# A change to a kernel

A Trainium2 kernel in raw Bass. Each change is traced through the code before it is run; then its result is given, and at the end why.

## The inputs

From the reference program:

~~~python
D_MODEL = 1024
BATCH = 1
SEQ = 512
DEPTH = 1
F32 = jnp.float32
EPS = 1e-6
MEM_LEN = 256
GRID_W = 64
CONV_W = 3
ML_HEADS = 4
ML_HEAD_DIM = 128
ML_WIDTH = ML_HEADS * ML_HEAD_DIM
ML_CHUNK = 64
NA_HEADS = 8
NA_HEAD_DIM = 64
NA_WIDTH = NA_HEADS * NA_HEAD_DIM
NA_WIN_ROWS_MAX = 8
NA_WIN_COLS = 16
XA_HEADS = 4
XA_HEAD_DIM = 128
XA_WIDTH = XA_HEADS * XA_HEAD_DIM
N_BRANCHES = 3
D_FF = 2816
IN_SPLITS = (ML_WIDTH, ML_WIDTH, ML_WIDTH, ML_WIDTH, 4 * ML_HEADS, 3 * NA_WIDTH, XA_WIDTH, N_BRANCHES * D_MODEL)
IN_WIDTH = sum(IN_SPLITS)
NEG_INIT = -1e30
DEPTH_2 = 2
N_A = DEPTH_2 // 2
N_B = DEPTH_2 - N_A
N_HEADS = 16
HEAD_DIM = D_MODEL // N_HEADS
Q_BLOCK = 128
_drawn_inputs = setup_inputs
def setup_inputs(seed=0):
    out = dict(first_inputs(seed))
    for name, value in second_inputs(seed + 1).items():
        if name != "x":
            out[name + "_2"] = value
    return out
def setup_inputs(seed=0):
    import zlib
    import numpy as np
    out = dict(_drawn_inputs(seed))
    spreads = {}
    factors = {'b_ml_igate': 8.0,
     'b_ml_conv': 7.156,
     'ml_norm_g': 2.826,
     'na_rpb': 5.397,
     'mem_norm_g': 8.0,
     'b_merge_gate': 8.0,
     'b_ffn_conv': 4.186,
     'attn_norm_2': 3.394,
     'ffn_norm_2': 5.395,
     'kv_norm_2': 28.728,
     'k_norm_2': 32.707,
     'q_norm_2': 27.253}
    for name, (base, spread) in spreads.items():
        noise = np.random.default_rng([zlib.crc32(name.encode()), seed]).standard_normal(out[name].shape)
        drawn = base * np.exp(spread * noise) if base else spread * noise
        out[name] = __import__('jax').numpy.asarray(drawn.astype(out[name].dtype))
    for name, factor in factors.items():
        out[name] = (out[name] * factor).astype(out[name].dtype)
    return out
~~~

## The kernel

This version passes the check below. Parts that the changes do not touch are left out, as marked.

~~~python
import numpy as np
import concourse.bass as bass
from concourse import mybir
F32 = mybir.dt.float32
F32R = mybir.dt.float32r
ALU = mybir.AluOpType
ACT = mybir.ActivationFunctionType
AX = mybir.AxisListType
P = 128
D = 1024
KB = D // P
S = 512
# ... lines 13 to 17 left out
NSLOT = 4
LO_PARTS = 4
UW = KB * P
EPS = 1e-6
NEG = -1e30
ML_H, XA_H, FA_PAIRS, NA_PAIRS = 4, 4, 8, 4
# ... lines 24 to 82 left out
    if _prev is not None and _prev[0] in ("memv", "nav", "mlv"):
# ... lines 84 to 99 left out
U, O = {}, {}
# ... lines 101 to 103 left out
    U[_n], O[_n] = _u, _o
# ... lines 105 to 107 left out
FA_LAST = FA_PAIRS - 1
# ... lines 109 to 111 left out
FA_PARTS = (((3, 0),), ((2, 0),), ((1, 0), (0, 2 * P)))
FA_N = (4 * P, 3 * P, 3 * P)
FA_G = len(FA_PARTS)
_o = O["fa"] + FA_L * FA_PAIRS
for _n, _nu, _no in (("bout", 8, 8), ("up2", 44, 44), ("down2", 24, 8)):
    U[_n], O[_n] = _u, _o
# ... lines 118 to 122 left out
def two_blocks(nc, A, out):
# ... lines 124 to 132 left out
    HB = fixed("HB", [P, 24])
# ... lines 134 to 146 left out
    WH = fixed("WH", [P, NSLOT, UW], F32R)
    WL = fixed("WL", [P, NSLOT, UW], F32R)
# ... lines 149 to 156 left out
    ONES = fixed("ONES", [P, P])
# ... lines 158 to 203 left out
    AHL = at("AHL", 0, [P, KB, 2, S], F32R)
    AH, AL = AHL[:, :, 0, :], AHL[:, :, 1, :]
# ... lines 206 to 208 left out
    FG = at("FG", 44, [P, 2, S])
    FX = at("FX", 48, [P, 2, S])
    FP = at("FP", 52, [P, 2, S])
    CB = at("CB", 56, [P, 2, 2, S])
    FY = at("FY", 64, [P, KB, S])
    FC = at("FC", 80, [16, 3, S])
    CD = at("CD", 86, [P, 2, 2, P])
    bank = [nc.alloc_psum_tensor(f"bank{b}", [P, S], F32) for b in range(8)]
    LB = bank[0:2]
    SB = bank[2:4]
    TRB = bank[4:6]
    OB = bank[6:8]
    NB = bank[7]
# ... lines 222 to 224 left out
    raw_full = [sem(f"raw_full{s}") for s in range(NSLOT)]
    hi_ready, lo_ready, unit_done = sem("hi_ready"), sem("lo_ready"), sem("unit_done")
    lin_free = sem("lin_free")
# ... lines 228 to 247 left out
    fgate_dve, fgate_act, fc_out = sem("fgate_dve"), sem("fgate_act"), sem("fc_out")
    cb_in = [sem("cb_in0"), sem("cb_in1")]
    q_raw, q_sq, q_sum, q_rs, fg_ready = (
        sem(n) for n in ("q_raw", "q_sq", "q_sum", "q_rs", "fg_ready"))
    f_src, f_trs, f_v, f_g, f_epi = (sem(n) for n in ("f_src", "f_trs", "f_v", "f_g", "f_epi"))
    fs_full, fs_read, fp_exp, fp_ready, ft_full, ft_out, fpv, fo_free, fy = (
        sem(n) for n in ("fs_full", "fs_read", "fp_exp", "fp_ready", "ft_full", "ft_out", "fpv", "fo_free",
                         "fy"))
    f_mask = sem("f_mask")
    oh_ready, ol_ready = sem("oh_ready"), sem("ol_ready")
    out_done = sem("out_done")
    def col(name, n=0, rows=slice(0, P)):
        return PAR[rows, bass.ds(COL[name] + n, 1)]
    def turn_of(g, j):
        return slice(2 * (g % 2) + j, 2 * (g % 2) + j + 1)
    def half_of(t, g, j):
        return t[:, j, M * (g % 2):M * (g % 2) + M]
    HBANK = [bank[4][:, 0:3 * (P + 1)].rearrange("p (q e) -> p q e", e=P + 1),
             bank[5][:, 0:3 * (P + 1)].rearrange("p (q e) -> p q e", e=P + 1),
             bank[6][:, 0:2 * (P + 1)].rearrange("p (q e) -> p q e", e=P + 1)]
    def h_place(d, q):
        return (d, q) if q < 3 else (2, d)
    def h_den(d, q):
        return 3 * d + q if q < 3 else 6 + d
    def blk(t, n):
        return t[:, bass.ds(n, 1), :].rearrange("p o s -> p (o s)")
    def f_name(p, s):
        return ("k", "q")[s] if p < FA_LAST else ("q", "k")[s]
    def f_head(p, s):
# ... lines 277 to 283 stand in the diff
    block = nc.Block()
    block.__enter__()
    @block.sync
    def _(sp):
        def load(u0, j, i, per, src, width):
            s = (u0 + j) % NSLOT
            if u0 + j >= NSLOT:
                sp.wait_ge(lo_ready, i * per + (u0 + j - NSLOT + 1))
            sp.dma_start(RAW[:, s, 0:width], src).then_inc(raw_full[s], 16)
        def stream(name, w, iters, per):
            with sp.Fori(0, iters) as i:
                for j in range(per):
# ... lines 296 to 305 left out
        for u in range(NATT):
# ... lines 307 to 312 left out
            if UNITS[u] in BIAS_AFTER:
                p = BIAS_AFTER[UNITS[u]]
                if p == 0:
                    sp.wait_ge(unit_done, 8)
# ... lines 317 to 349 left out
        def round_(p):
            for j in range(4):
                if p < FA_PAIRS:
                    load(U["fa"], 4 * p + j, 0, 0, A["w_fa"][4 * p + j, :, :], UW)
                if p >= 1 and j == 2:
# ... lines 355 to 357 left out
                    if pp >= 2:
                        sp.wait_ge(fs_read, 2 * FA_G * (pp - 1))
# ... lines 360 to 363 left out
        stream("bout", A["w_bout"], 2, 4)
        stream("up2", A["w_up2"], 11, 4)
        stream_down("down2", A["w_down2"])
        for n in range(KB):
            sp.wait_ge(lin_free, O["down2"] + n + 3)
# ... lines 369 to 371 left out
    def _(pool):
        def lo(u0, j, i, per):
            s = (u0 + j) % NSLOT
            pool.wait_ge(hi_ready, i * per + (u0 + j + 1))
            for c in range(LO_PARTS):
                w = slice(c * UW // LO_PARTS, (c + 1) * UW // LO_PARTS)
                last = nc.gpsimd.tensor_tensor(WL[:, s, w], RAW[:, s, w], WH[:, s, w].bitcast(F32), ALU.subtract)
# ... lines 379 to 383 left out
        for t, v in ((ONES, 1.0), (BLK, 0.0), (IDN, 0.0), (LO, 1.0), (UP, 1.0), (EPSC, EPS), (ZERO, 0.0)):
# ... lines 385 to 440 left out
        def f_masks(pp, g):
# ... lines 442 to 444 left out
            else:
                pool.wait_ge(fs_read, 2 * FA_G * pp + 2 * g)
# ... lines 447 to 466 left out
    def _(act):
        A_ = nc.scalar.activation
        def hi(u0, j, i, per):
            if not isinstance(i, int) or u0 + j + i * per < NUNITS:
                s = (u0 + j) % NSLOT
                act.wait_ge(raw_full[s], i * (16 * per // NSLOT) + 16 * ((u0 + j) // NSLOT + 1))
                if u0 + j >= NSLOT:
                    act.wait_ge(unit_done, i * per + (u0 + j - NSLOT + 1))
                A_(WH[:, s, :], RAW[:, s, :], ACT.Copy).then_inc(hi_ready, 1)
        AHEAD = 3
        LN_EXP = "natural_log_exp_and_others"
        def split(src, n, name, g, dst, width=S):
# ... lines 479 to 482 left out
            A_(dst, src, ACT.Identity, scale=g).then_inc(sq_ready, 1)
        def rstd(name, dst, width, inv):
# ... lines 485 to 489 left out
            A_(dst, TE[:, 0:width], ACT.Exp, scale=-0.5).then_inc(r_ready, 1)
# ... lines 491 to 509 left out
        for t, (un, st) in enumerate(SLOTS):
# ... lines 511 to 559 left out
            if 1 in finishing(st):
# ... lines 561 to 566 left out
                A_(HS[:], HS[:], ACT.Ln, scale=1.0 / P, bias=EPSC[:, 0:1])
                act.drain()
                A_(HS[:], HS[:], ACT.Exp, scale=-0.5)
                act.drain()
                for q in range(TB):
                    last = A_(HQ[:, q, :], HQ[:, q, :], ACT.Copy, scale=HS[:, q:q + 1])
                last.then_inc(h_rs, 1)
            if un and un[0] in HALF:
                k = sum(1 for x in UNITS[:u] if x[0] in HALF)
                act.wait_ge(half_act, k + 1)
                if un[0] == "mlo":
                    A_(SO[:, un[1] % 2, :], TA[:], ACT.Tanh, scale=0.5).then_inc(y_arg, 1)
                elif un[0] == "mg":
                    q = un[1]
                    c = (2 - q % 3) * KB + q // 3
                    A_(EG[:, q, :], TA[:], ACT.Tanh, scale=0.5, bias=HB[:, c:c + 1])\
                        .then_inc(y_arg, 1)
                else:
                    A_(TA[:], TC[:], ACT.Tanh, scale=0.5).then_inc(y_arg, 1)
            if t == GATE_T + 1:
                act.wait_ge(gate_dve, 1)
                A_(GT[:, 2, :], GT[:, 2, :], ACT.Abs)
                act.drain()
                A_(GT[:, 2, :], GT[:, 2, :], ACT.Exp, scale=-1.0)
                act.drain()
                A_(GT[:, 2, :], GT[:, 2, :], ACT.Ln, bias=ONES[0:64, 0:1]).then_inc(gate_act, 1)
            if t == GATE_T + 4:
                act.wait_ge(gate_dve, 2)
                A_(GU[:, 1, :], GU[:, 1, :], ACT.Exp, scale=-1.0).then_inc(gate_act, 1)
                act.dma_start(gates_d[0, :, :], GU[:, 0, :]).then_inc(gates_out, 16)
            if st == ("end", 4, 3):
                act.wait_ge(y_done, ML_H)
                for n in range(8, 12):
                    A_(YH[:, n, :], Y[:, n, :], ACT.Identity, scale=col("mlg", n - 8)).then_inc(yh_ready, 1)
# ... lines 601 to 607 left out
        with act.Fori(1, 4) as i:
            for n in range(2):
                for b in range(3):
                    hi(UM, 6 * n + b + AHEAD, i, 12)
                    act.wait_ge(mg_arg, i * 6 + (3 * n + b - 5))
                    A_(TC[:] if b == 0 else TD[:] if b == 1 else TE[:], TA[:], ACT.Tanh, scale=0.5,
                       bias=HB[:, bass.ds(i * 2 + ((2 - b) * KB + n), 1)]).then_inc(mg_act, 1)
# ... lines 615 to 617 left out
        def residual(name, iters, per, outs, gain, last=False, unrolled=None, have=0):
            def body(i, at_end, after=None):
                for j in range(per):
# ... lines 621 to 624 left out
                    if (j + 1) % (per // outs) == 0:
                        n = j // (per // outs)
                        nn = i * outs + n
                        if not last:
                            act.wait_ge(lin_free, i * outs + (O[name] + n + 3))
                            act.wait_ge(split_ready, i * outs + (SPL[name] + n))
                            A_(blk(XH, nn), blk(X, nn), ACT.Identity, scale=col(gain, nn))
                            if name == "down0":
                                A_(TE[:], blk(X, nn), ACT.Square, scale=GE[:, bass.ds(nn, 1)])
# ... lines 634 to 637 left out
            else:
# ... lines 639 to 645 left out
                if name == "down0":
                    act.preload_act_table_set(LN_EXP)
                    act.wait_ge(fin_sum, 1)
                    A_(TD[:], bank[6][:], ACT.Ln, scale=1.0 / D, bias=EPSC[:, 1:2])
                    act.wait_ge(norm_sum, NORM[name] + 1)
                    act.drain()
                    A_(SS[:], TD[:], ACT.Exp, scale=-0.5)
# ... lines 653 to 665 left out
        with act.Fori(0, 2) as i:
            for n in range(4):
                for r in range(3):
                    hi(U["ain"], 3 * n + r + AHEAD, i, 12)
                act.wait_ge(a_ready, i * 4 + (n + 1))
                A_(blk(AH, i * 4 + n), TA[:], ACT.Copy).then_inc(ah_ready, 1)
        residual("aout", 2, 4, 4, "fg1")
        up("up1", 1, 11, ACT.Silu)
        def other_split(n):
            A_(AH[:, n, :], X[:, n, :], ACT.Identity, scale=col("ag1", n)).then_inc(ah_ready, 1)
        def during_down1(j):
            if j in (22, 23):
                act.wait_ge(unit_done, U["down1"] + j)
                for n in range(4) if j == 22 else range(4, KB - 1):
                    other_split(n)
# ... lines 681 to 686 stand in the diff
                act.wait_ge(unit_done, U["fa"] + 4 * FA_LAST + 2)
            A_(AH[:, n, :], FY[:, n, :], ACT.Copy).then_inc(oh_ready, 1)
        def squared(p, s):
            act.wait_ge(q_raw, 2 * p + s + 1)
            if 2 * p + s:
                act.wait_ge(q_sum, 2 * p + s)
            A_(SQ[:], f_head(p, s), ACT.Square).then_inc(q_sq, 1)
        def head_rstd(p, s):
            act.wait_ge(q_sum, 2 * p + s + 1)
            if 2 * p + s:
                act.wait_ge(f_epi, 2 * p + s)
            A_(TD[:], f_bank(p, f_name(p, s) + "s")[:], ACT.Ln, scale=1.0 / 64, bias=EPSC[:, 0:1])
            act.drain()
            A_(TD[:], TD[:], ACT.Exp, scale=-0.5).then_inc(q_rs, 1)
        def out_gate(p):
            g = FG[:, p % 2, :]
            act.wait_ge(f_g, p + 1)
            A_(g, g, ACT.Exp, scale=-1.0)
            act.drain()
            A_(g, g, ACT.Ln, bias=ONES[:, 0:1])
            act.drain()
            A_(g, g, ACT.Exp, scale=-1.0).then_inc(fg_ready, 1)
        def exps(pp, g):
            c = FA_G * pp + g
            for j in range(2):
                act.wait_ge(fs_read, 2 * c + j + 1)
                for n, (t, o) in enumerate(FA_PARTS[g]):
                    w, a = slice(o, o + P * (t + 1)), slice(2 * j + n, 2 * j + n + 1)
                    last = A_(FX[:, j, w], FX[:, j, w], ACT.Exp, scale=-1.0, bias=NX[:, a], accum_out=RS[:, a])
                last.then_inc(fp_exp, 1)
        def turned(pp, g):
            c = FA_G * pp + g
# ... lines 719 to 723 left out
        def round_(p):
            for s in range(4):
                if p < FA_PAIRS:
                    hi(U["fa"], 4 * p + s + AHEAD, 0, 0)
                elif s == 0:
                    hi(U["bout"], AHEAD, 0, 0)
                if p < FA_LAST and s >= 2:
                    head_rstd(p, s - 2)
                if p == FA_LAST and s == 2:
                    head_rstd(p, 0)
                if p == FA_PAIRS and s == 0:
                    head_rstd(FA_LAST, 1)
                    o_split(FA_LAST - 1)
                if p >= 1 and s < FA_G:
                    exps(p - 1, s)
                if p >= 1 and s == 0:
                    out_gate(p - 1)
# ... lines 741 to 753 stand in the diff
                    turned(p - 1, s)
                if p == FA_LAST and s >= 2:
# ... lines 756 to 762 stand in the diff
    @block.vector
    def _(dve):
        v = nc.vector
        def split(src, n, name, g, h, l, width=S, acc=SS):
            c = SPL[name] + n
            dve.wait_ge(sq_ready, c + 1)
            v.tensor_tensor(acc[:, 0:width], acc[:, 0:width], (SQ, TE)[c % 2][:, 0:width], ALU.add)
            v.scalar_tensor_tensor(out=l, in0=src, scalar=g, in1=h.bitcast(F32), op0=ALU.mult,
                                   op1=ALU.subtract).then_inc(split_ready, 1)
        dve.sem_inc(lin_free, 2)
        v.memset(SS[:], 0.0)
# ... lines 774 to 784 left out
        for n in range(KB):
            split(MEMT[:, n, :], n, "mem", col("mem_g", n), MH[:, n, :], ML[:, n, :], M, TD)
            dve.drain()
        def x_split(n):
            split(X[:, n, :], n, "x", col("mix_g", n), XH[:, n, :], XL[:, n, :])
# ... lines 790 to 792 left out
        def read_lin(ev, out_, in1, scalar=None):
            b = LB[LEV[ev] % 2]
# ... lines 795 to 802 left out
        def conv3(c, taps, n, bias, off):
            mid = 0 - off
            w = [col(x, n) for x in taps]
            if bias is not None:
                v.tensor_scalar(TC[:], c[:], w[mid], col(bias, n), ALU.mult, ALU.add)
# ... lines 808 to 810 left out
            for k in range(3):
# ... lines 812 to 815 left out
                if d < 0:
                    last = v.scalar_tensor_tensor(out=TC[:, -d:S], in0=c[:, 0:S + d], scalar=w[k],
                                                  in1=TC[:, -d:S], op0=ALU.mult, op1=ALU.add)
                else:
                    last = v.scalar_tensor_tensor(out=TC[:, 0:S - d], in0=c[:, d:S], scalar=w[k],
                                                  in1=TC[:, 0:S - d], op0=ALU.mult, op1=ALU.add)
            return last
        def head_out(h):
            dve.wait_ge(mpv_done, 4 * h + 4)
            for n, sl in ((0, slice(0, 3)), (1, slice(3, 6)), (2, slice(6, 8))):
# ... lines 826 to 829 left out
            for n, sl in ((0, slice(0, 3)), (1, slice(3, 6)), (2, slice(6, 8))):
# ... lines 831 to 839 left out
            for q in range(TB):
                b, n = h_place(1, q)
                c = h_den(1, q)
                last = v.scalar_tensor_tensor(out=HQ[:, q, :], in0=HBANK[b][:, n, 0:P], scalar=ND[:, c:c + 1],
                                              in1=HQ[:, q, :], op0=ALU.mult, op1=ALU.add)
            last.then_inc(nd_free, 1)
            dve.drain().then_inc(h_ready, 1)
        def branch(gates, b, bank_):
            v.scalar_tensor_tensor(out=gates[b], in0=gates[b], scalar=1.0, in1=bank_[:], op0=ALU.add, op1=ALU.mult)\
                .then_inc(lin_free, 1)
            dve.drain()
            if b == 1:
                v.tensor_tensor(gates[0], gates[0], gates[1], ALU.add)
# ... lines 853 to 856 left out
        for t, (un, st) in enumerate(SLOTS):
# ... lines 858 to 862 left out
            if st and st[0] in ("xa", "na"):
# ... lines 864 to 866 left out
                for j in range(2):
# ... lines 868 to 874 left out
                    v.tensor_tensor_reduce(out=half_of(SX, g, j), in0=SB[j][:, 0:M], in1=b, scale=1.0, scalar=NEG,
                                           op0=ALU.add, op1=ALU.max, accum_out=MX[:, turn_of(g, j)])\
# ... lines 877 to 883 left out
            for pk, pp, ps in done:
# ... lines 885 to 887 left out
                if pk == "xa":
                    v.tensor_copy(Y[:, 2 * pp, :], OB[0][:])
                    v.tensor_copy(Y[:, 2 * pp + 1, :], OB[1][:]).then_inc(o_free, 1)
                else:
                    v.tensor_copy(by_rows(Y[:, 4 + pp, :], False), by_rows(OB[0][:], True)).then_inc(o_free, 1)
# ... lines 893 to 919 left out
            if un:
                kind, n = un
                dve.wait_ge(unit_done, UIDX[un] + 1)
# ... lines 923 to 972 left out
            if t == GATE_T + 3:
# ... lines 974 to 979 left out
                v.tensor_tensor(GU[:, 1, :], GT[:, 2, :], GU[:, 0, :], ALU.add).then_inc(gate_dve, 1)
                dve.drain().then_inc(v_src, 1)
            for e in EXTRA[t]:
# ... lines 983 to 985 left out
                if e[0] == "ht":
                    v.scalar_tensor_tensor(out=Y[:, 8 + e[1], :], in0=SO[:, e[1] % 2, :], scalar=1.0, in1=b[:],
                                           op0=ALU.add, op1=ALU.mult).then_inc(lin_free, 1)
# ... lines 989 to 1008 left out
            if st and st[0] == "end":
                for n in range(8, 12) if st[2] == 3 else ():
                    dve.wait_ge(yh_ready, n + 1)
                    v.scalar_tensor_tensor(out=YL[:, n, :], in0=Y[:, n, :], scalar=col("mlg", n - 8),
                                           in1=YH[:, n, :].bitcast(F32), op0=ALU.mult, op1=ALU.subtract)\
                        .then_inc(mrg_lo, 1)
        def merged(i, n, gates):
            v.tensor_tensor(gates[0], gates[0], gates[2], ALU.add)
# ... lines 1017 to 1022 left out
        for j in range(4):
            n, b = (j + 2) // 3, (j + 2) % 3
            gates = [EG[:, 3 * n + c, :] for c in range(3)]
            dve.wait_ge(unit_done, U["merge"] + j + 1)
            branch(gates, b, LB[(O["merge"] + j) % 2])
            if b == 2:
                merged(0, n, gates)
        with dve.Fori(1, 4) as i:
            for n in range(2):
                for b in range(3):
                    j = 6 * n + b
                    dve.wait_ge(unit_done, i * 12 + (UM + j + 1))
                    v.tensor_tensor(TA[:], LB[(OM + j) % 2][:], R[:], ALU.mult).then_inc(lin_free, 1)
                    dve.drain().then_inc(mg_arg, 1)
                    dve.wait_ge(mg_act, i * 6 + (3 * n + b - 5))
                for b in range(3):
                    j = 6 * n + 3 + b
                    dve.wait_ge(unit_done, i * 12 + (UM + j + 1))
                    branch((TC[:], TD[:], TE[:]), b, LB[(OM + j) % 2])
                merged(i, n, (TC[:], TD[:], TE[:]))
        def residual(name, iters, per, outs, gain, last=False, unrolled=None, banks=None):
# ... lines 1044 to 1047 left out
            def body(i):
                for n in range(outs):
# ... lines 1050 to 1052 left out
                    dve.wait_ge(unit_done, i * per + (U[name] + (n + 1) * per // outs))
                    b = banks[nn] if banks else LB[(O[name] + n) % 2]
                    v.tensor_tensor(blk(X, nn), blk(X, nn), b[:], ALU.add).then_inc(lin_free, 1)
                    if not last:
                        dve.drain()
                        dve.wait_ge(sq_ready, i * outs + (SPL[name] + n + 1))
                        v.tensor_tensor(SS[:], SS[:], SQ[:], ALU.add)
                        if name == "down0":
                            v.tensor_tensor(TC[:], TC[:], TE[:], ALU.add)
                        v.scalar_tensor_tensor(out=blk(XL, nn), in0=blk(X, nn), scalar=col(gain, nn),
# ... lines 1063 to 1072 left out
        def up(name, l, iters, off, taps, bias):
            with dve.Fori(0, iters) as i:
                for n in range(2):
                    nn = i * 2 + n
                    dve.wait_ge(unit_done, i * 4 + (U[name] + 2 * n + 1))
                    v.tensor_tensor(TA[:], LB[0 if (O[name] % 2) == 0 else 1][:], R[:], ALU.mult)\
                        .then_inc(lin_free, 1)
                    dve.drain()
                    conv3(TA, taps, nn, bias, off).then_inc(conv_ready, 1)
                    dve.wait_ge(unit_done, i * 4 + (U[name] + 2 * n + 2))
                    v.tensor_tensor(TE[:], LB[1 if (O[name] % 2) == 0 else 0][:], R[:], ALU.mult)\
# ... lines 1084 to 1093 left out
        with dve.Fori(0, 2) as i:
            for n in range(4):
                for r, dst in enumerate((TE, TD, TA)):
                    j = 3 * n + r
                    dve.wait_ge(unit_done, i * 12 + (U["ain"] + j + 1))
                    v.tensor_tensor(dst[:], LB[(O["ain"] + j) % 2][:], SS[:], ALU.mult).then_inc(lin_free, 1)
# ... lines 1100 to 1105 left out
                v.scalar_tensor_tensor(out=blk(X, i * 4 + n), in0=blk(X, i * 4 + n), scalar=col("fin", i * 4 + n),
                                       in1=R[:], op0=ALU.mult, op1=ALU.mult)
                dve.wait_ge(ah_ready, i * 4 + (n + 1))
                v.tensor_tensor(blk(AL, i * 4 + n), TA[:], blk(AH, i * 4 + n).bitcast(F32), ALU.subtract)\
# ... lines 1110 to 1113 left out
        def other_split(n):
            dve.wait_ge(ah_ready, KB + n + 1)
            v.scalar_tensor_tensor(out=AL[:, n, :], in0=X[:, n, :], scalar=col("ag1", n),
                                   in1=AH[:, n, :].bitcast(F32), op0=ALU.mult, op1=ALU.subtract)\
                .then_inc(al_ready, 1)
        def during_down1(nn):
            if nn == KB - 1:
                for n in range(KB - 1):
                    other_split(n)
        residual("down1", 2, 12, 4, "kvg", unrolled=during_down1)
        v.memset(TE[0:16, :], 1.0)
# ... lines 1125 to 1136 stand in the diff
            dve.wait_ge(unit_done, U["fa"] + 4 * p + j + 1)
            v.tensor_tensor(f_head(p, s), f_bank(p, f_name(p, s))[:], R[:], ALU.mult).then_inc(lin_free, 1)
            dve.drain().then_inc(q_raw, 1)
        def head_sums(p, s):
            dve.wait_ge(q_rs, 2 * p + s + 1)
            n = f_name(p, s)
            v.scalar_tensor_tensor(out=SS[:], in0=f_bank(p, n + "s")[:], scalar=64 * EPS, in1=TD[:],
                                   op0=ALU.add, op1=ALU.mult).then_inc(lin_free, 1)
            head = f_head(p, s)
            v.scalar_tensor_tensor(out=head, in0=head, scalar=col(n + "n"), in1=TD[:],
                                   op0=ALU.mult, op1=ALU.mult)
# ... lines 1148 to 1150 left out
        def head_done(p, s):
            head = f_head(p, s)
            v.scalar_tensor_tensor(out=head, in0=SS[:], scalar=1.5, in1=head, op0=ALU.add, op1=ALU.mult)\
                .then_inc(f_epi, 1)
        def mins(pp, g):
            c = FA_G * pp + g
            dve.wait_ge(f_mask, c + 1)
            for j in range(2):
# ... lines 1159 to 1161 left out
                for n, (t, o) in enumerate(FA_PARTS[g]):
                    w = slice(o, o + P * (t + 1))
                    bias = CB[:, pp % 2, j, 0:P * (t + 1)] if t else CD[:, pp % 2, j, :]
                    last = v.tensor_tensor_reduce(out=FX[:, j, w], in0=SB[j][:, w], in1=bias, scale=1.0, scalar=-NEG,
                                                  op0=ALU.add, op1=ALU.min,
                                                  accum_out=NX[:, 2 * j + n:2 * j + n + 1])
                last.then_inc(fs_read, 1)
        def shares(pp, g):
            c = FA_G * pp + g
            for j in range(2):
                dve.wait_ge(fp_exp, 2 * c + j + 1)
                a = slice(2 * j, 2 * j + len(FA_PARTS[g]))
                v.reciprocal(RI[:, a], RS[:, a])
                dve.drain()
                for n, (t, o) in enumerate(FA_PARTS[g]):
                    w = slice(o, o + P * (t + 1))
                    last = v.tensor_scalar(FX[:, j, w], FX[:, j, w], RI[:, 2 * j + n:2 * j + n + 1], None, ALU.mult)
                last.then_inc(fp_ready, 1)
        def value_head(p, j):
            dve.wait_ge(unit_done, U["fa"] + 4 * p + j + 1)
            v.tensor_tensor(TC[:], f_bank(p, "v")[:], R[:], ALU.mult).then_inc(lin_free, 1)
            dve.drain().then_inc(f_src, 1)
        def gate_in(p, j):
            dve.wait_ge(unit_done, U["fa"] + 4 * p + j + 1)
            v.tensor_tensor(FG[:, p % 2, :], f_bank(p, "g")[:], R[:], ALU.mult).then_inc(lin_free, 1)
            dve.drain()
            v.tensor_scalar(FG[:, p % 2, :], FG[:, p % 2, :], -87.0, None, ALU.max)
# ... lines 1189 to 1194 left out
        def round_(p):
            if p == FA_PAIRS:
                head_sums(FA_LAST, 1)
                head_done(FA_LAST, 1)
                o_gate(FA_LAST - 1)
                o_split(FA_LAST - 1)
                values_out(FA_LAST)
                for g in range(FA_G):
                    mins(FA_LAST, g)
                    shares(FA_LAST, g)
                o_gate(FA_LAST)
                o_split(FA_LAST)
                return
            for s in range(4):
# ... lines 1209 to 1214 stand in the diff
                    shares(p - 1, s)
                if refine >= 0:
                    head_done(p, refine)
                use = FA_UNITS[p][s]
# ... lines 1219 to 1235 stand in the diff
                    v.tensor_tensor_scan(FC[:, 1, :], TE[0:16, :], FC[:, 0, :], 0.0, ALU.mult, ALU.add)\
                        .then_inc(fgate_dve, 1)
                if p >= 2 and s == 0:
                    o_gate(p - 2)
                if p == FA_LAST and s >= 2:
                    for n in range(3 * s - 6, 3 * s - 3):
                        o_split(n)
        fa_rounds(round_)
        residual("bout", 2, 4, 4, "fg2", banks=BOUT)
        up("up2", 2, 11, -2, ("fc20", "fc21", "fc22"), None)
        residual("down2", 2, 12, 4, None, last=True)
    @block.tensor
    def _(pe):
        mm = nc.tensor.matmul
        def unit(u0, j, i, per, kc, xh, xl, k0, dst, start=True, stop=True, width=S, ready=None, halfway=None):
            s = (u0 + j) % NSLOT
            pe.wait_ge(lo_ready, i * per + (u0 + j + 1))
            for k in range(kc):
# ... lines 1254 to 1257 left out
                w = slice(k * P, (k + 1) * P)
                a, b = xh[:, k0 + k, 0:width], xl[:, k0 + k, 0:width]
                mm(dst[:, 0:width], WH[:, s, w], a, start=start and k == 0, stop=False)
                mm(dst[:, 0:width], WH[:, s, w], b, start=False, stop=False)
                last = mm(dst[:, 0:width], WL[:, s, w], a, start=False, stop=stop and k == kc - 1)
            last.then_inc(unit_done, 1)
        def norm(name, src, width, total):
# ... lines 1265 to 1267 left out
            if name == "down0":
                mm(bank[6][:], ONES[:], TC[:], start=True, stop=True).then_inc(fin_sum, 1)
            mm(NB[:, 0:width], ONES[:], src, start=True, stop=True).then_inc(norm_sum, 1)
# ... lines 1271 to 1275 left out
        def products(st):
            kind, p, s = st
            g = SIDX[st]
            for j in range(2):
# ... lines 1280 to 1285 left out
                for k in range(MB):
                    if kind == "xa":
                        dst = OB[j][:, P * s:P * (s + 1)]
                        w = MV[:, k, (2 * p + j) * P:(2 * p + j + 1) * P]
                    else:
                        dst = OB[0][64 * j:64 * j + 64, P * s:P * (s + 1)]
                        w = VN[:, p % 2, KEY0[s] // 64 + 2 * k, 64 * j:64 * j + 64]
                    last = mm(dst, w, half_of(PT, g, j)[:, k * P:(k + 1) * P], start=k == 0, stop=k == MB - 1)
                last.then_inc(pv_done, 1)
        def ml_products(h, s):
# ... lines 1296 to 1304 left out
            for d in range(2):
                for q in range(s, TB) if d == 0 else range(s + 1):
# ... lines 1307 to 1309 left out
                    last = mm(HBANK[b][:, n, :], (PT, PB)[d][:, m % 2, P * q:P * (q + 1)], V[:, h % 2, s, :],
                              start=first, stop=final)
            last.then_inc(mpv_done, 1)
        for t, (un, st) in enumerate(SLOTS):
            before = SLOTS[t - 1][1] if t else None
            if st and st[0] in ("xa", "na"):
# ... lines 1316 to 1319 left out
                for j in range(2):
                    if g >= 1:
                        pe.wait_ge(s_read, 2 * g + j - 1)
                    if kind == "xa":
                        h = 2 * p + j
                        mm(SB[j][:, 0:M], XQ[:, h, P * s:P * (s + 1)], MK[:, h, :], start=True, stop=True)\
                            .then_inc(s_full, 1)
                    else:
                        r = slice(64 * j, 64 * j + 64)
                        mm(SB[j][:, 0:M], QN[r, p % 2, P * s:P * (s + 1)], KN[r, p % 2, KEY0[s]:KEY0[s] + M],
                           start=True, stop=True)\
                            .then_inc(s_full, 1)
            if st and st[0] == "ml":
# ... lines 1333 to 1340 left out
                mm(SB[m % 2][:], K[:, h % 2, P * s:P * (s + 1)], Q[:, h % 2, :], start=True, stop=True)\
# ... lines 1342 to 1399 left out
        def branch(u0, o0, j, i, b):
            pe.wait_ge(lin_free, i * 12 + (o0 + j + 1))
            unit(u0, j, i, 12, 4, YH, YL, 4 * b, LB[(o0 + j) % 2],
                 ready=(mrg_lo, 0) if isinstance(i, int) and j == 0 else None)
        for j in range(4):
            branch(U["merge"], O["merge"], j, 0, (j + 2) % 3)
        with pe.Fori(1, 4) as i:
            for j in range(12):
                if j % 6 < 3:
                    pe.wait_ge(lin_free, i * 12 + (OM + j + 1))
                    unit(UM, j, i, 12, KB, XH, XL, 0, LB[(OM + j) % 2])
                else:
                    branch(UM, OM, j, i, j % 6 - 3)
        def linear(name, iters, per, xh, xl, ready, norm_of=None, halfway=None):
            def body(i, first):
                for j in range(per):
                    pe.wait_ge(lin_free, i * per + (O[name] + j + 1))
                    if first and j == 0:
                        unit(U[name], j, i, per, KB, xh, xl, 0, LB[O[name] % 2], ready=ready,
# ... lines 1419 to 1421 left out
                    else:
                        unit(U[name], j, i, per, KB, xh, xl, 0, LB[(O[name] + j) % 2])
# ... lines 1424 to 1426 left out
        def down(name, l):
            with pe.Fori(0, 2) as i:
                for j in range(12):
                    if j % 3 == 0:
                        pe.wait_ge(lin_free, i * 4 + (O[name] + j // 3 + 1))
                    k0 = sum(DOWN_KC[:j % 3])
                    unit(U[name], j, i, 12, DOWN_KC[j % 3], FH, FL, k0, LB[(O[name] + j // 3) % 2],
# ... lines 1434 to 1440 left out
        linear("aout", 2, 4, AH, AL, (al_ready, 0))
        linear("up1", 11, 4, XH, XL, after("aout"), "aout")
        down("down1", 1)
        pe.wait_ge(lin_free, O["f"] + 1)
        unit(U["f"], 0, 0, 0, KB, XH, XL, 0, LB[O["f"] % 2], ready=after("down1"))
        norm("down1", SS[:], S, SPL["down1"] + KB)
        def f_scores(pp, g):
            c = FA_G * pp + g
            if g == 0:
                pe.wait_ge(f_epi, 2 * (pp + 1))
            for j in range(2):
                if c >= 1:
                    pe.wait_ge(fs_read, 2 * c + j - 1)
                r = slice(64 * j, 64 * j + 64)
                for t, o in FA_PARTS[g]:
                    last = mm(SB[j][:, o:o + P * (t + 1)], FQ[r, pp % 2, P * t:P * (t + 1)],
                              FK[r, pp % 2, 0:P * (t + 1)], start=True, stop=True)
                last.then_inc(fs_full, 1)
        def f_transposes(pp, g):
            c = FA_G * pp + g
# ... lines 1461 to 1467 left out
        def f_products(pp, g):
            c = FA_G * pp + g
            pe.wait_ge(ft_out, 2 * c + 2)
            if g == 0:
                pe.wait_ge(f_v, pp + 1)
                if pp:
                    pe.wait_ge(fo_free, pp)
            for t, o in FA_PARTS[g]:
                for k in range(t + 1):
                    for j in range(2):
                        last = mm(OB[0][64 * j:64 * j + 64, P * t:P * (t + 1)], FV[:, pp % 2, k, 64 * j:64 * j + 64],
                                  FP[:, j, o + k * P:o + (k + 1) * P], start=k == 0, stop=k == t)
                        if (t, o) == FA_PARTS[g][-1] and k == t:
                            last.then_inc(fpv, 1)
        def f_unit(p, s):
            use = FA_UNITS[p][s]
            pe.wait_ge(lin_free, O["fa"] + FA_L * p + FA_USE[p][use] + 1)
            xh, xl = (XH, XL) if use in ("k", "v") else (AH, AL)
            unit(U["fa"], 4 * p + s, 0, 0, KB, xh, xl, 0, f_bank(p, use),
                 ready=(al_ready, KB) if p == 0 and s == 1 else None)
        def f_sums(p, s):
            use = f_name(p, s) + "s"
            pe.wait_ge(lin_free, O["fa"] + FA_L * p + FA_USE[p][use] + 1)
            pe.wait_ge(q_sq, 2 * p + s + 1)
            mm(f_bank(p, use)[:], BLK[:], SQ[:], start=True, stop=True).then_inc(q_sum, 1)
        def f_turn(p):
            pe.wait_ge(lin_free, O["fa"] + FA_L * p + FA_USE[p]["vt"] + 1)
# ... lines 1495 to 1497 left out
            last.then_inc(f_trs, 1)
        def bout(n, k0, k1):
            if k0 == 0:
                pe.wait_ge(lo_ready, U["bout"] + n + 1)
            slot = (U["bout"] + n) % NSLOT
            for k in range(k0, k1):
                if n == 0:
                    pe.wait_ge(ol_ready, k + 1)
                w = slice(k * P, (k + 1) * P)
                mm(BOUT[n][:], WH[:, slot, w], AH[:, k, :], start=k == 0, stop=False)
                mm(BOUT[n][:], WH[:, slot, w], AL[:, k, :], start=False, stop=False)
# ... lines 1509 to 1518 stand in the diff
                bout(1, 0, pp)
                f_transposes(pp, 0)
                f_scores(pp, 1)
                bout(2, 0, pp)
# ... lines 1523 to 1535 stand in the diff
                return
            for s in range(4):
                if p >= 1 and s < FA_G:
                    f_scores(p - 1, s)
                f_unit(p, s)
                use = FA_UNITS[p][s]
                if s == 1:
                    f_sums(p, 0)
                if (p < FA_LAST and s == 2) or (p == FA_LAST and s == 3):
                    f_sums(p, 1)
                if p < FA_LAST and s == 3:
                    f_turn(p)
                if p >= 1 and s < FA_G:
                    f_transposes(p - 1, s)
                if p >= 1 and s >= 1:
                    f_products(p - 1, s - 1)
        fa_rounds(round_)
        linear("up2", 11, 4, XH, XL, after("bout"), "bout")
# ... lines 1554 to 1560 left out
def kernel(**inp):
# ... lines 1562 to 1572 left out
    bi, bf = g["b_ml_igate"][0], g["b_ml_fgate"][0]
    for q, (src, b) in enumerate(((0, bi[0]), (2, bi[1]), (1, bf[0]), (3, bf[1]))):
# ... lines 1575 to 1592 left out
    w_fa = np.stack([x[p] for p in range(FA_PAIRS) for x in ((uq, ug, uk, uv) if p == FA_LAST else (uk, uq, uv, ug))])
# ... lines 1594 to 1606 left out
    par = {"mix_g": g["mix_norm_g"][0], "mem_g": g["mem_norm_g"][0], "mlb": g["b_ml_conv"][0],
           "mlg": g["ml_norm_g"][0], "bmg": g["b_merge_gate"][0], "fg0": g["ffn_norm_g"][0],
           "fb0": g["b_ffn_conv"][0], "gb": gb, "ag0": g["attn_norm_2"][0], "ag1": g["attn_norm_2"][1],
           "fg1": g["ffn_norm_2"][0], "fg2": g["ffn_norm_2"][1], "kvg": g["kv_norm_2"], "bf": bfc,
# ... lines 1611 to 1635 left out
~~~

## The check

Each version is built for the chip and then run in the instruction-level simulator with its race detector on. The run must end, and the outputs must be finite and agree with the reference within bounds. A version can fail by a data race, a semaphore race, a deadlock, NaN or inf, wrong values, a read of memory that it has not written, or a refusal by the build. The simulator fills memory that was never written with NaN and refuses most reads of bytes that still belong to an earlier tile.

## Change 1, to the kernel above

~~~diff
--- before.py
+++ after.py
@@ -277,7 +277,7 @@
         return (FK if f_name(p, s) == "k" else FQ)[:, p % 2, :]
     def f_bank(p, use):
         return LB[(O["fa"] + FA_L * p + FA_USE[p][use]) % 2]
-    BOUT = [bank[7], LB[(O["bout"] + 1) % 2], LB[O["bout"] % 2], bank[3], bank[2], bank[4], bank[5], bank[6]]
+    BOUT = [bank[7], LB[(O["bout"] + 1) % 2], LB[O["bout"] % 2], bank[2], bank[3], bank[4], bank[5], bank[6]]
     def fa_rounds(round_):
         for p in range(FA_PAIRS + 1):
             round_(p)
@@ -681,6 +681,12 @@
         residual("down1", 2, 12, 4, "kvg", unrolled=during_down1)
         hi(U["f"], AHEAD, 0, 0)
         other_split(KB - 1)
+        act.wait_ge(fgate_dve, 1)
+        A_(FC[:, 2, :], FC[:, 2, :], ACT.Abs)
+        act.drain()
+        A_(FC[:, 2, :], FC[:, 2, :], ACT.Exp, scale=-1.0)
+        act.drain()
+        A_(FC[:, 2, :], FC[:, 2, :], ACT.Ln, bias=ONES[0:16, 0:1]).then_inc(fgate_act, 1)
         def o_split(n):
             act.wait_ge(fy, n + 1)
             if n == 0:
@@ -741,13 +747,6 @@
                 if p < FA_PAIRS and (s == 0 or s == (2 if p == FA_LAST else 1)):
                     squared(p, 1 if s else 0)
                 if p == 0 and s == 1:
-                    act.wait_ge(fgate_dve, 1)
-                    A_(FC[:, 2, :], FC[:, 2, :], ACT.Abs)
-                    act.drain()
-                    A_(FC[:, 2, :], FC[:, 2, :], ACT.Exp, scale=-1.0)
-                    act.drain()
-                    A_(FC[:, 2, :], FC[:, 2, :], ACT.Ln, bias=ONES[0:16, 0:1]).then_inc(fgate_act, 1)
-                if p == 0 and s == 3:
                     act.wait_ge(fgate_dve, 2)
                     act.dma_start(fc_d[:, :], FC[:, 1, :]).then_inc(fc_out, 16)
                 if p >= 1 and s < FA_G:
@@ -756,7 +755,6 @@
                     for n in range(3 * s - 6, 3 * s - 3):
                         o_split(n)
         fa_rounds(round_)
-        o_split(FA_LAST)
         residual("bout", 2, 4, 4, "fg2", unrolled=lambda j: None, have=1)
         up("up2", 2, 11, ACT.Silu)
         residual("down2", 2, 12, 4, None, last=True)
@@ -1125,12 +1123,19 @@
         dve.wait_ge(unit_done, U["f"] + 1)
         v.tensor_tensor(FC[:, 1, :], LB[O["f"] % 2][0:16, :], R[0:16, :], ALU.mult).then_inc(lin_free, 1)
         other_split(KB - 1)
+        dve.drain()
+        v.tensor_scalar(FC[:, 1, :], FC[:, 1, :], col("bf", 0, slice(0, 16)), None, ALU.add)
+        dve.drain()
+        v.tensor_scalar(FC[:, 0, :], FC[:, 1, :], 0.0, None, ALU.min)
+        v.tensor_copy(FC[:, 2, :], FC[:, 1, :]).then_inc(fgate_dve, 1)
         def o_split(n):
             dve.wait_ge(oh_ready, n + 1)
             v.tensor_tensor(AL[:, n, :], FY[:, n, :], AH[:, n, :].bitcast(F32), ALU.subtract).then_inc(ol_ready, 1)
         def o_gate(pp):
             dve.wait_ge(fpv, 2 * FA_G * (pp + 1))
             dve.wait_ge(fg_ready, pp + 1)
+            if pp == FA_LAST:
+                v.tensor_tensor(AH[:, pp, :], OB[0][:], FG[:, pp % 2, :], ALU.mult).then_inc(oh_ready, 1)
             v.tensor_tensor(FY[:, pp, :], OB[0][:], FG[:, pp % 2, :], ALU.mult).then_inc(fo_free, 1)
             dve.drain().then_inc(fy, 1)
         def raw_head(p, s, j):
@@ -1209,6 +1214,8 @@
                 if p >= 1 and s < FA_G:
                     mins(p - 1, s)
                 refine = s - 2 if p < FA_LAST else 0 if s == 2 else -1
+                if p == 0 and s == 2:
+                    value_head(p, s)
                 if refine >= 0:
                     head_sums(p, refine)
                 if p >= 1 and s < FA_G:
@@ -1219,17 +1226,13 @@
                 if use in ("k", "q"):
                     raw_head(p, 1 if s else 0, s)
                 elif use == "v":
-                    value_head(p, s)
+                    if p:
+                        value_head(p, s)
                 else:
                     gate_in(p, s)
                     if p < FA_LAST:
                         values_out(p)
-                if p == 0 and s == 1:
-                    v.tensor_scalar(FC[:, 1, :], FC[:, 1, :], col("bf", 0, slice(0, 16)), None, ALU.add)
-                    dve.drain()
-                    v.tensor_scalar(FC[:, 0, :], FC[:, 1, :], 0.0, None, ALU.min)
-                    v.tensor_copy(FC[:, 2, :], FC[:, 1, :]).then_inc(fgate_dve, 1)
-                if p == 0 and s == 2:
+                if p == 0 and s == 0:
                     dve.wait_ge(fgate_act, 1)
                     v.tensor_tensor(FC[:, 0, :], FC[:, 0, :], FC[:, 2, :], ALU.subtract)
                     dve.drain()
@@ -1509,10 +1512,22 @@
                 last = mm(BOUT[n][:], WL[:, slot, w], AH[:, k, :], start=False, stop=k == KB - 1)
             if k1 == KB:
                 last.then_inc(unit_done, 1)
+        def bout_ends(count):
+            k = KB - 1
+            w = slice(k * P, (k + 1) * P)
+            pe.wait_ge(oh_ready, KB)
+            for n in range(count):
+                slot = (U["bout"] + n) % NSLOT
+                mm(BOUT[n][:], WH[:, slot, w], AH[:, k, :], start=False, stop=False)
+                mm(BOUT[n][:], WL[:, slot, w], AH[:, k, :], start=False, stop=False)
+            pe.wait_ge(ol_ready, KB)
+            for n in range(count):
+                slot = (U["bout"] + n) % NSLOT
+                mm(BOUT[n][:], WH[:, slot, w], AL[:, k, :], start=False, stop=True).then_inc(unit_done, 1)
         def round_(p):
             if p == FA_PAIRS:
                 pp = FA_LAST
-                bout(0, 0, pp)
+                bout(0, 0, pp - 1)
                 f_turn(pp)
                 f_scores(pp, 0)
                 pe.wait_ge(lin_free, O["bout"] + 2)
@@ -1523,13 +1538,13 @@
                 f_products(pp, 0)
                 f_transposes(pp, 1)
                 f_scores(pp, 2)
-                pe.wait_ge(fs_read, 2 * FA_G * FA_PAIRS)
+                f_products(pp, 1)
+                pe.wait_ge(fs_read, 2 * FA_G * FA_PAIRS - 1)
                 bout(3, 0, pp)
-                f_products(pp, 1)
                 f_transposes(pp, 2)
+                bout(0, pp - 1, pp)
                 f_products(pp, 2)
-                for n in range(4):
-                    bout(n, pp, KB)
+                bout_ends(4)
                 pe.wait_ge(fo_free, FA_PAIRS)
                 for n in range(4, KB):
                     bout(n, 0, KB)
~~~

### Trace

1. The hunks in order.
 - BOUT: units 3 and 4 swap banks, so unit 3 takes bank[2] (SB[0]) and unit 4 takes bank[3] (SB[1]).
 - Scalar, gate: Abs/Exp/Ln on FC[:,2] move ahead of the rounds. The wait on fgate_dve for 2 and the fc_d DMA move from (p 0, s 3) to (p 0, s 1).
 - Scalar, end: `o_split(FA_LAST)` is removed, so there is one fewer oh_ready increment and one fewer fy wait.
 - Vector, gate: bias, min and copy move before the rounds, and the drain after other_split is new. The fgate_act part moves from s 2 to s 0.
 - Vector, o_gate: for pp = 7 it writes AH[:,7] and increments oh_ready.
 - Vector, round 0: value_head(0,2) moves ahead of head_sums at s 2.
 - Tensor: `bout_ends` is new, bout(0) is split 0..6 and 6..7, f_products(pp,1) is earlier, and the fs_read wait drops from 48 to 47.

2. Bank swap. FA_G = 3 and FA_PAIRS = 8, so the total of fs_read is 2*3*8 = 48. Vector `mins` runs j = 0 then j = 1, each with `.then_inc(fs_read, 1)`. For pp = 7, g = 2, c = 23, j = 0 makes fs_read 47 and j = 1 makes it 48. Is bank[2] free at 47? SB[0] is bank[2], and its last reader is mins(7,2) j = 0, which completes at 47. bout(3,0,7) writes BOUT[3] = bank[2]. Vector is then reading bank[3], a different bank. The Trainium skill's PSUM page puts collisions at bank × quadrant, so this pair is clear.

3. Who waits 48 before bank[3]? Unit 4 goes to bank[3] after `pe.wait_ge(fo_free, FA_PAIRS)`. fo_free 8 comes from o_gate(7), which Vector issues after the mins and which depends on fpv = 48, itself after f_transposes(7,2), hence after exps(7,2) j = 1, which waits fs_read 48. The chain closes.

4. Tensor order in the last round: bout(0,0,6), f_turn, scores 0, bout(1,0,7), transposes 0, scores 1, bout(2,0,7), products 0, transposes 1, scores 2, products 1, wait 47, bout 3, transposes 2, bout(0,6,7), products 2, bout_ends. Does products 1 deadlock by being earlier? It waits ft_out for c = 22, 2*22+2 = 46, produced after transposes(7,1), which precedes it. That needs Scalar's turned(7,1) only. scores(7,2) was issued already, so Vector's mins(7,2) is fed. f_transposes(7,2) follows products 1, as before. No cycle shows.

5. The reads of AH by bout. With n = 0, `pe.wait_ge(ol_ready, k + 1)` per k. bout(0,0,6) waits ol_ready 1..6, and bout(0,6,7) waits 7. Units 1 and 2 in bout(1,0,7) and bout(2,0,7), issued earlier, have n != 0 and so no ol_ready wait. They read AH[:,6] and AL[:,6] for k = 6. Previously bout(0,0,7) ran first and waited ol_ready 7, which covered them. Now only 6 has been waited.

6. Does another wait before bout(1) cover ol_ready 7? The printed ones between are f_turn(7): `lin_free >= ...vt + 1` plus lines left out; f_scores(7,0): f_epi 16 and fs_read 2*21-1 = 41 for j = 0, 42 for j = 1; and `lin_free, O["bout"] + 2`. Vector's round 8 order is head_sums(7,1), head_done(7,1), o_gate(6), o_split(6), values_out(7), mins(7,0)... o_split(6) raises ol_ready to 7. f_epi 16 comes at head_done(7,1), before o_split(6), so it does not cover. lin_free O["bout"]+2: the increments to lin_free come from Vector in order. The rank needed is the count before units 1 and 2 of bout in LB; each LB release raises it, and two banks mean lin_free starts at 2.

7. Count it. A wait of `O[name] + j + 1` is for LEV number O+j, needing LEV O+j-2 released; the initial 2 plus O+j-1 releases gives O+j+1. So O["bout"]+2 needs all events up to index O["bout"]-1 released, that is, every fa event. FA_LAST round events include vt, whose release is in values_out(7), whose body is in the lines left out. By the order of `f_turn(pp)` on Tensor in round 8 and `values_out(FA_LAST)` after o_split(6) on Vector, vt of pair 7 is the last fa event. It is written by f_turn(7), which Tensor issues here, into an LB bank; the reader is values_out(7). BOUT[1] = LB[(O+1)%2] and BOUT[2] = LB[O%2] take the two LB banks, so the wait must be for the release of both the vt bank and the other one: O["bout"]+2 is exactly all fa events done.

8. Does that release imply ol_ready 7? values_out(7) is issued after o_split(6), and Vector is in-order: the Trainium skill's PSUM page states the VectorE queue is strict FIFO. The relevant write, `v.tensor_tensor(AL[:,6,:]...).then_inc(ol_ready,1)`, precedes. Is completion order guaranteed? The Trainium skill's VectorE page says the next op starts only after the pipe empties, but warns that this is not a visibility fence for a same-engine read. A later instruction's lin_free increment fires at its own completion on the in-order engine, after AL[6] completes. The kernel relies on this elsewhere: the fs_read counts name the last instruction for both. AH[6] is written by Scalar before oh_ready 7, on which Vector waited, so it is ordered through it. The unseen release line is only inferred, but its count agrees with the wait.

9. Vector's o_gate(6) in turn needs fpv 42 from products(6,2). Tensor's round 7 issues products only through s-1 = 2 at s = 3, so products(6,2) is already issued. fg_ready 7 comes from Scalar out_gate(6), round 7. No cycle: scores(7,0) does not need it.

10. New AH[:,7] write. Vector o_gate(7) writes AH[:,7] in F32R, then FY[:,7]. Who read AH[:,7] before? Tensor's fa units use AH as input; the last q or g use in pair 7 is at s = 0 and 1 (order uq, ug, uk, uv). o_gate(7) waits fpv 48, completed by Tensor after those units in program order. Earlier Scalar o_split for n = 0 waited `U["fa"] + 4*FA_LAST + 2`. Clear.

11. oh_ready is now raised by Scalar 7 times and by Vector once. Could the 8th come early? Vector's increment follows o_split(6), which waits oh_ready 7, so Scalar's seven are complete. The Vector wait `oh_ready, 8` in o_split(7) is met by its own increment; FY[:,7] then reads through it after `dve.drain()`. bout_ends waits oh_ready 8, a single meaning. Different engines incrementing one semaphore are ordered here.

12. Precision and rows: AH is written F32R by an ALU mult, so it holds the rounded value; AL = FY - AH. FY is computed with the same operands. o_split does not read OB. fo_free comes after both OB reads. Good.

13. bout_ends sums, for k = 7: WH·AH, WL·AH, WH·AL, three terms for each of four units, start=False, stop on the last. WH slot for n = 0..3 are four distinct slots, and lo_ready was waited when k0 = 0 in each. bout(0,6,7) has k0 = 6, no wait needed. unit_done gives +1 each in order 0..3. bout(n,0,7) has k1 = 7, stop False, no unit_done. Bank[7] (NB, OB[1]) for BOUT[0] accumulates in between other banks' groups; no other user is printed in the last round. f_products uses OB[0] = bank[6], which is BOUT[7], after fo_free.

14. Bank[4] and bank[5] go to units 5 and 6 after fo_free, as transposes precede. Residual on Scalar had `o_split(FA_LAST)` gone; residual "bout" with have=1 only issues hi and Squares. Units 4..7 reuse WH slots after unit_done, which bout_ends provides before bout(4). hi for unit 4 waits unit_done U+1, given by bout_ends, not dependent on Scalar's later work. lo_ready follows. Scalar's ACT of XH[:,nn] waits lin_free. FY reads by Scalar are fine.

15. Gate move. Vector writes FC[:,1] from LB and R, then other_split, drain, bias add, drain, min, copy with fgate_dve 1. The copy and the min both only read FC[:,1]. Scalar waits 1, works on FC[:,2], gives fgate_act 1. Before that Scalar runs other_split(7), feeding Vector's other_split(7). R is formed from norm, whose Scalar work sits in residual's end, before. Scalar hi calls: U["f"] with AHEAD 3 covers fa unit 2 at most; Tensor unit "f" needs only earlier ones. No stall cycle.

16. At (0, s 0): Vector raw_head(0,0), then waits fgate_act, subtract, drain, and the scan gives fgate_dve 2. It reads FC[:,0] from the min, complete behind the drain of raw_head. Scalar at (0,1) waits 2 after squared(0,1), which waits q_raw 2, from Vector raw_head(0,1) at s 1, after the scan. squared(0,1) also waits q_sum 1, from Tensor f_sums(0,0) at s 1. No cycle. TE rows hold 1.0, set by the memset before; TE[0:16] is untouched in round 0 on the printed lines. Activation sets: Abs, Exp and Ln sit with LN_EXP loaded already; if not, loads are placed by the build.

17. value_head(0,2) ahead of head_sums(0,0). FA_USE numbers the LB events; lin_free is a count. Tensor order in round 0: unit k (s0), unit q (s1), sums ks (s1), unit v (s2), sums qs (s2), unit g (s3), vt. Events 0 k, 1 q, 2 ks, 3 v, 4 qs, ... Vector now releases k, q, v, ks in that order unless FA_USE was already different. Tensor unit v waits lin_free for index 3: needs events 0,1 released, i.e. v goes to the bank of q. sums qs, index 4, needs events 0..2 released: count O+4+1. After k, q, v (3 releases) that count is met, yet bank of index 4 is that of ks, index 2, not released: head_sums(0,0) still reads it.

18. Test it: is FA_USE indexed by Tensor issue order? The wait formula `FA_L*p + FA_USE + 1` forces it. f_sums(0,1) waits lin_free O+5 and q_sq 2. lin_free after k, q, v releases is O+2+3 = O+5: met. q_sq 2 comes from Scalar squared(0,1) at s = 1, before head_rstd(0,0) at s = 2. Scalar head_rstd(0,0) reads the ks bank by Ln, and Vector head_sums reads it after q_rs 1. Neither is waited on by f_sums(0,1). Does SQ ordering help? squared(0,1) waits q_sum 1 only.

19. So at s 2 Tensor, after unit v's unit_done, waits for v's release O+5, then writes the sums of q to the ks bank, while Vector's head_sums(0,0), issued right after value_head, reads that bank, with Scalar's Ln possibly too. Nothing orders the write after the read. On values: the ks bank would be overwritten. In the earlier order, ks release was third and the count covered it. Even if the left-out FA_USE table put v before ks, Tensor's order (f_sums(p,0) at s 1, unit v at s 2) is printed and the banks alternate by parity.

20. The left-out FA_USE might give v and ks swapped positions? Then v index 2, ks 3: ks would share q's bank, v k's bank, and sums qs index 4 would share v's: safe, with ks needing lin_free O+4 = two releases, k and q, available at s 1. The table line is unseen, but the old code released ks before v in pairs 0 to 6 and passed, with FA_USE serving these pairs alike, and pairs 1 to 6 still release ks (head_sums, s 2) before v. Under the swapped table qs in pair 1 would wait three releases k, q, ks with v's bank unread, a fault in the passing version. So the printed order is k, q, ks, v.

21. Forecast. The end-of-kernel rewrite and gate move close. The first fault is in round 0: the q sums matmul can meet its lin_free count by v's release while ks is still being read in the same PSUM bank. A data race is expected, ahead of any wrong values.

Verdict before the run: it fails with a data race (chance of passing: 13 in 100).

### Result

The version failed with a data race.

~~~text
PsumBankConflict: PSUM bank conflict (core 0): PE WRITE(bank0) and the earlier DVE READ(bank0) both use PSUM bank 0, partitions 0-31, and nothing orders them: the earlier instruction is DVE instruction #1122 and engine PE is only synchronized with DVE instructions through #1121.
Prior Instruction I-7136 : DVE TensorScalarPtr wait:S[q_rs]>=1 out=[dt.float32@SS_66_set:[[512, 128], [1, 512]]] in=[dt.float32@bank0_set:[[512, 128], [1, 512]], 0.000064, dt.float32@TD_70_set:[[512, 128], [1, 512]]] op0=AluOpType.add reverse0=False op1=AluOpType.mult reverse1=False apply_transpose=False is_tensor_scalar_addr=False is_scalar_tensor_tensor=True is_tensor_tensor_scan=False negate_second_output=False  update:S[lin_free]++1
Current Instruction I-12772 :  PE Matmult wait:S[q_sq]>=2 out=[dt.float32@bank0_set:[[512, 128], [1, 512]]] in=[dt.float32@SQ_67_set:[[512, 128], [1, 512]], dt.float32@BLK_73_set:[[128, 128], [1, 128]]] start_tensor_calc=True stop_tensor_calc=True tile_size=(128, 128) tile_position=(0, 0)  update:S[q_sum]++1
~~~

## Trying a fix

Steps 17 to 19 found this. DVE #1122 is `head_sums(0,0)` reading bank0 after `q_rs` 1; the matmul waiting `q_sq` 2 is `f_sums(0,1)`. Its count reaches only #1121. It must count four releases, k, q, v and ks, which also keeps the early `value_head`.

~~~diff
--- before.py
+++ after.py
@@ -1491,5 +1491,5 @@
         def f_sums(p, s):
             use = f_name(p, s) + "s"
-            pe.wait_ge(lin_free, O["fa"] + FA_L * p + FA_USE[p][use] + 1)
+            pe.wait_ge(lin_free, O["fa"] + FA_L * p + FA_USE[p][use] + (2 if p == 0 and s == 1 else 1))
             pe.wait_ge(q_sq, 2 * p + s + 1)
             mm(f_bank(p, use)[:], BLK[:], SQ[:], start=True, stop=True).then_inc(q_sum, 1)
~~~

The fourth release is the increment of `head_sums(0,0)`, which itself follows Scalar's Ln through `q_rs`, so both readers finish before the write. It needs only `q_sum` 1 and unit v, both issued earlier on Tensor, so no cycle appears. The following g unit already counts four releases. The remaining risk is a fault hidden in the rewritten last round, where `oh_ready` has two writers and left-out lines matter. Chance of passing: 84 in 100.

The patched version passed the check.

The run confirms the repair: the patched version passes, in the simulator only. The patch cures the fault and keeps the early `value_head`. "It must count four releases" holds only with that call kept; releasing the k sums before v would also do. "It needs only `q_sum` 1 and unit v" is false: Scalar also passes `hi` and `act.wait_ge(fgate_dve, 2)` before `head_rstd(0, 0)`. The count rests on the left-out `FA_USE`.

## Why change 1 failed

A wait on a counting semaphore guards a bank only if its count cannot be met before that bank's last readers are done. Before the change, `head_sums` ahead of `value_head` made the k sums the third release, which the count of `f_sums(0, 1)` included; after it, the third release was v's, in the other bank. By the Trainium skill's PSUM page, such a write raises `PSUM_COLLISION` and spoils data where it overlaps a VectorE read in time; a run on the chip could give wrong values.

The trace in hindsight. The forecast was right, and by the real cause: steps 17 to 19 decided it, and the message confirms the pair and the bank.

Step 14 is false where it says "residual "bout" with have=1 only issues hi and Squares"; the printed `residual` body also runs `A_(blk(XH, nn), blk(X, nn), ACT.Identity, scale=col(gain, nn))`. Step 18 is false where it says "squared(0,1) waits q_sum 1 only": the printed `squared` also waits `q_raw` for 2, as step 16 says. That wait comes from `raw_head(0, 1)`, before the read in `head_sums`, so the conclusion stands.

The order in step 17 rested on the left-out `FA_USE` table. Step 20 argued it from the passing code, and the runs agree with it. Steps 6 to 8 (`values_out`, the release of "vt") and step 16 (activation sets) also rested on left-out lines. The patched version keeps the end-of-kernel rewrite and the gate move and passed the check, which agrees with what steps 2 to 16 concluded of them, in the simulator only.

To carry over. When a consumer's releases on one shared counting semaphore are reordered, check that every waiter's count still stands for the particular buffer it will overwrite, taking the producer's issue order and the bank parity together.
